# Earlier streaming and accumulation of the attention-gate modulation groups (16 to 18) around the query/key/value projections

A Trainium2 kernel in raw Bass, reviewed for correctness before it was run.

## The reference

~~~python
import jax, jax.numpy as jnp
from jax import lax
import numpy as np
D_MODEL = 2048
BATCH = 1
SEQ = 256
DEPTH = 1
CTX_LEN = 256
GRID_W = 64
MLA_HEADS = 8
QK_NOPE_DIM = 128
QK_ROPE_DIM = 64
V_HEAD_DIM = 128
Q_LORA_RANK = 512
KV_LORA_RANK = 256
MLA_WIDTH = MLA_HEADS * V_HEAD_DIM
ATTN_SCALE = (QK_NOPE_DIM + QK_ROPE_DIM) ** -0.5
ROPE_BASE = 10000.0
Q_BLOCK = 128
CONV_WIDTH = D_MODEL - MLA_WIDTH
CONV_K = 3
Q_END = Q_LORA_RANK
KV_END = Q_END + KV_LORA_RANK
KR_END = KV_END + QK_ROPE_DIM
IN_COLS = KR_END + 3 * CONV_WIDTH
N_EXPERTS = 32
N_EXPERT_GROUPS = 4
TOPK_GROUPS = 2
TOP_K = 4
EXPERT_FF = 256
SHARED_FF = 512
ROUTED_SCALE = 2.5
N_MOD = 6
NORM_EPS = 1e-6
kernel_name = "hybrid_mla_shortconv_moe_dit_block"
def rmsnorm(x, g):
    xf = x.astype(jnp.float32)
    y = xf * lax.rsqrt(jnp.mean(xf * xf, axis=-1, keepdims=True) + NORM_EPS)
    return (y * g.astype(jnp.float32)).astype(x.dtype)
def modulated_norm(x, g, shift, scale):
    return rmsnorm(x, g) * (1 + scale) + shift
def axial_rope_tables(rows):
    row = jnp.repeat(jnp.arange(rows, dtype=jnp.float32), GRID_W)
    col = jnp.tile(jnp.arange(GRID_W, dtype=jnp.float32), rows)
    nf = QK_ROPE_DIM // 4
    inv = ROPE_BASE ** (-jnp.arange(nf, dtype=jnp.float32) / nf)
    ang = jnp.concatenate([row[:, None] * inv, col[:, None] * inv], axis=-1)
    return jnp.cos(ang), jnp.sin(ang)
def apply_axial_rope(x, cos, sin):
    bshape = (cos.shape[0],) + (1,) * (x.ndim - 3) + (cos.shape[-1],)
    cos = cos.reshape(bshape).astype(x.dtype)
    sin = sin.reshape(bshape).astype(x.dtype)
    nf = QK_ROPE_DIM // 4
    half = QK_ROPE_DIM // 2
    def rot(v, cs, sn):
        v1, v2 = v[..., :nf], v[..., nf:]
        return jnp.concatenate([v1 * cs - v2 * sn, v2 * cs + v1 * sn], axis=-1)
    return jnp.concatenate([rot(x[..., :half], cos[..., :nf], sin[..., :nf]),
                            rot(x[..., half:], cos[..., nf:], sin[..., nf:])], axis=-1)
def mla_query(q_a, p, rope):
    q = rmsnorm(q_a, p["q_a_norm"]) @ p["w_q_b"]
    q = q.reshape(q.shape[:-1] + (MLA_HEADS, QK_NOPE_DIM + QK_ROPE_DIM))
    qn, qr = q[..., :QK_NOPE_DIM], q[..., QK_NOPE_DIM:]
    if rope is not None:
        qr = apply_axial_rope(qr, *rope)
    return qn, qr
def mla_kv(kv_a, k_rope, p, rope):
    kv = rmsnorm(kv_a, p["kv_a_norm"]) @ p["w_kv_b"]
    kv = kv.reshape(kv.shape[:-1] + (MLA_HEADS, QK_NOPE_DIM + V_HEAD_DIM))
    kn, v = kv[..., :QK_NOPE_DIM], kv[..., QK_NOPE_DIM:]
    kr = apply_axial_rope(k_rope, *rope) if rope is not None else k_rope
    return kn, kr, v
def mla_attention(qn, qr, kn, kr, v):
    b, n = qn.shape[0], qn.shape[1]
    nb = n // Q_BLOCK
    def block(q):
        qn_b, qr_b = q
        s = (jnp.einsum("bqhd,bkhd->bhqk", qn_b, kn)
             + jnp.einsum("bqhr,bkr->bhqk", qr_b, kr)) * ATTN_SCALE
        pr = jax.nn.softmax(s.astype(jnp.float32), axis=-1).astype(v.dtype)
        return jnp.einsum("bhqk,bkhd->bqhd", pr, v)
    qn_blocks = qn.reshape(b, nb, Q_BLOCK, MLA_HEADS, QK_NOPE_DIM).swapaxes(0, 1)
    qr_blocks = qr.reshape(b, nb, Q_BLOCK, MLA_HEADS, QK_ROPE_DIM).swapaxes(0, 1)
    o = lax.map(block, (qn_blocks, qr_blocks))
    return o.swapaxes(0, 1).reshape(b, n, MLA_WIDTH)
def gated_short_conv(g_b, g_c, h, w_conv):
    u = g_c * h
    y = lax.conv_general_dilated(u, w_conv[:, None, :], window_strides=(1,),
                                 padding=((CONV_K // 2, CONV_K // 2),),
                                 dimension_numbers=("NWC", "WIO", "NWC"),
                                 feature_group_count=CONV_WIDTH)
    return g_b * y
def merge_head_groups(o_mla, o_conv, p):
    o = jnp.concatenate([rmsnorm(o_mla, p["o_norm_mla"]), rmsnorm(o_conv, p["o_norm_conv"])], axis=-1)
    return o @ p["w_out"]
def route(xf, w_router, bias):
    t = xf.shape[0]
    s = jax.nn.sigmoid((xf @ w_router).astype(jnp.float32))
    sel = s + bias.astype(jnp.float32)
    grp = sel.reshape(t, N_EXPERT_GROUPS, N_EXPERTS // N_EXPERT_GROUPS)
    gscore = lax.top_k(grp, 2)[0].sum(-1)
    _, gidx = lax.top_k(gscore, TOPK_GROUPS)
    gmask = jax.nn.one_hot(gidx, N_EXPERT_GROUPS, dtype=jnp.float32).sum(-2) > 0
    emask = jnp.repeat(gmask, N_EXPERTS // N_EXPERT_GROUPS, axis=-1)
    _, idx = lax.top_k(jnp.where(emask, sel, -jnp.inf), TOP_K)
    w = jnp.take_along_axis(s, idx, axis=-1)
    w = w / jnp.sum(w, axis=-1, keepdims=True) * ROUTED_SCALE
    return idx, w
def moe_ffn(h, p):
    shp = h.shape
    xf = h.reshape(-1, shp[-1])
    idx, w = route(xf, p["w_router"], p["router_bias"])
    comb = jnp.sum(jax.nn.one_hot(idx, N_EXPERTS, dtype=jnp.float32) * w[..., None], axis=1)
    g = jnp.einsum("td,edf->tef", xf, p["w_exp_gate"])
    u = jnp.einsum("td,edf->tef", xf, p["w_exp_up"])
    a = jax.nn.silu(g) * u * comb[..., None].astype(xf.dtype)
    routed = jnp.einsum("tef,efd->td", a, p["w_exp_down"])
    shared = (jax.nn.silu(xf @ p["w_sh_gate"]) * (xf @ p["w_sh_up"])) @ p["w_sh_down"]
    return (routed + shared).reshape(shp)
def context_update(h_c, nc, kn_c, kr_c, v_c, mods_c, p):
    _, _, ga_c, sf_c, scf_c, gf_c = mods_c
    w_in = p["w_in"]
    qn_c, qr_c = mla_query(nc @ w_in[:, :Q_END], p, None)
    o_mla = mla_attention(qn_c, qr_c, kn_c, kr_c, v_c)
    g_b, g_c, hh = jnp.split(nc @ w_in[:, KR_END:], 3, axis=-1)
    o_conv = gated_short_conv(g_b, g_c, hh, p["conv_w"])
    h_c = h_c + ga_c * merge_head_groups(o_mla, o_conv, p)
    return h_c + gf_c * moe_ffn(modulated_norm(h_c, p["ffn_norm"], sf_c, scf_c), p)
def setup_inputs(seed: int = 0) -> dict:
    key = jax.random.key(seed)
    ks = jax.random.split(key, 26)
    f32 = jnp.float32
    def nrm(k, shape, s):
        return jax.random.normal(k, shape, f32) * s
    def gain(k, shape):
        return 1.0 + 0.02 * jax.random.normal(k, shape, f32)
    d = D_MODEL
    return {
        "x": nrm(ks[0], (BATCH, SEQ, d), 1.0),
        "c": nrm(ks[1], (BATCH, d), 1.0),
        "ctx": nrm(ks[2], (BATCH, CTX_LEN, d), 1.0),
        "c_ctx": nrm(ks[3], (d,), 1.0),
        "w_mod": nrm(ks[4], (DEPTH, d, N_MOD * d), 0.5 * d ** -0.5),
        "b_mod": nrm(ks[5], (DEPTH, N_MOD * d), 0.02),
        "attn_norm": gain(ks[6], (DEPTH, d)),
        "w_in": nrm(ks[7], (DEPTH, d, IN_COLS), d ** -0.5),
        "q_a_norm": gain(ks[8], (DEPTH, Q_LORA_RANK)),
        "w_q_b": nrm(ks[9], (DEPTH, Q_LORA_RANK, MLA_HEADS * (QK_NOPE_DIM + QK_ROPE_DIM)), Q_LORA_RANK ** -0.5),
        "kv_a_norm": gain(ks[10], (DEPTH, KV_LORA_RANK)),
        "w_kv_b": nrm(ks[11], (DEPTH, KV_LORA_RANK, MLA_HEADS * (QK_NOPE_DIM + V_HEAD_DIM)), KV_LORA_RANK ** -0.5),
        "conv_w": nrm(ks[12], (DEPTH, CONV_K, CONV_WIDTH), CONV_K ** -0.5),
        "o_norm_mla": gain(ks[13], (DEPTH, MLA_WIDTH)),
        "o_norm_conv": gain(ks[14], (DEPTH, CONV_WIDTH)),
        "w_out": nrm(ks[15], (DEPTH, d, d), d ** -0.5),
        "ffn_norm": gain(ks[16], (DEPTH, d)),
        "w_router": nrm(ks[17], (DEPTH, d, N_EXPERTS), d ** -0.5),
        "router_bias": nrm(ks[18], (DEPTH, N_EXPERTS), 0.01),
        "w_exp_gate": nrm(ks[19], (DEPTH, N_EXPERTS, d, EXPERT_FF), d ** -0.5),
        "w_exp_up": nrm(ks[20], (DEPTH, N_EXPERTS, d, EXPERT_FF), d ** -0.5),
        "w_exp_down": nrm(ks[21], (DEPTH, N_EXPERTS, EXPERT_FF, d), EXPERT_FF ** -0.5),
        "w_sh_gate": nrm(ks[22], (DEPTH, d, SHARED_FF), d ** -0.5),
        "w_sh_up": nrm(ks[23], (DEPTH, d, SHARED_FF), d ** -0.5),
        "w_sh_down": nrm(ks[24], (DEPTH, SHARED_FF, d), SHARED_FF ** -0.5),
        "final_norm": gain(ks[25], (d,)),
    }
def reference(x, c, ctx, c_ctx, w_mod, b_mod, attn_norm, w_in, q_a_norm, w_q_b, kv_a_norm, w_kv_b,
              conv_w, o_norm_mla, o_norm_conv, w_out, ffn_norm, w_router, router_bias,
              w_exp_gate, w_exp_up, w_exp_down, w_sh_gate, w_sh_up, w_sh_down, final_norm):
    n_lat = x.shape[1]
    ROWS = n_lat // GRID_W
    rope = axial_rope_tables(ROWS)
    silu_c = jax.nn.silu(c)
    silu_cc = jax.nn.silu(c_ctx)[None, :]
    h_x, h_c = x, ctx
    for l in range(DEPTH):
        p = {"w_in": w_in[l], "q_a_norm": q_a_norm[l], "w_q_b": w_q_b[l], "kv_a_norm": kv_a_norm[l],
             "w_kv_b": w_kv_b[l], "conv_w": conv_w[l], "o_norm_mla": o_norm_mla[l],
             "o_norm_conv": o_norm_conv[l], "w_out": w_out[l], "ffn_norm": ffn_norm[l],
             "w_router": w_router[l], "router_bias": router_bias[l], "w_exp_gate": w_exp_gate[l],
             "w_exp_up": w_exp_up[l], "w_exp_down": w_exp_down[l], "w_sh_gate": w_sh_gate[l],
             "w_sh_up": w_sh_up[l], "w_sh_down": w_sh_down[l]}
        mods_x = jnp.split((silu_c @ w_mod[l] + b_mod[l])[:, None, :], N_MOD, axis=-1)
        mods_c = jnp.split((silu_cc @ w_mod[l] + b_mod[l])[:, None, :], N_MOD, axis=-1)
        sa_x, sca_x, ga_x, sf_x, scf_x, gf_x = mods_x
        nc = modulated_norm(h_c, attn_norm[l], mods_c[0], mods_c[1])
        pc = nc @ w_in[l][:, Q_END:KR_END]
        kn_c, kr_c, v_c = mla_kv(pc[..., :KV_LORA_RANK], pc[..., KV_LORA_RANK:], p, None)
        nx = modulated_norm(h_x, attn_norm[l], sa_x, sca_x)
        q_a, kv_a, k_rope, g_b, g_c, hh = jnp.split(
            nx @ w_in[l], [Q_END, KV_END, KR_END, KR_END + CONV_WIDTH, KR_END + 2 * CONV_WIDTH], axis=-1)
        qn, qr = mla_query(q_a, p, rope)
        kn_x, kr_x, v_x = mla_kv(kv_a, k_rope, p, rope)
        o_mla = mla_attention(qn, qr,
                              jnp.concatenate([kn_c, kn_x], axis=1),
                              jnp.concatenate([kr_c, kr_x], axis=1),
                              jnp.concatenate([v_c, v_x], axis=1))
        o_conv = gated_short_conv(g_b, g_c, hh, p["conv_w"])
        h_new = h_x + ga_x * merge_head_groups(o_mla, o_conv, p)
        h_new = h_new + gf_x * moe_ffn(modulated_norm(h_new, p["ffn_norm"], sf_x, scf_x), p)
        if l + 1 < DEPTH:
            h_c = context_update(h_c, nc, kn_c, kr_c, v_c, mods_c, p)
        h_x = h_new
    return rmsnorm(h_x, final_norm)
_drawn_inputs = setup_inputs
def setup_inputs(seed=0):
    import zlib
    import numpy as np
    out = dict(_drawn_inputs(seed))
    spreads = {}
    factors = {'attn_norm': 3.251,
     'q_a_norm': 7.341,
     'o_norm_mla': 3.425,
     'o_norm_conv': 3.056,
     'final_norm': 2.717}
    for name, (base, spread) in spreads.items():
        noise = np.random.default_rng([zlib.crc32(name.encode()), seed]).standard_normal(out[name].shape)
        drawn = base * np.exp(spread * noise) if base else spread * noise
        out[name] = __import__('jax').numpy.asarray(drawn.astype(out[name].dtype))
    for name, factor in factors.items():
        out[name] = (out[name] * factor).astype(out[name].dtype)
    return out
~~~

## The kernel before

This version passed the check below.

Parts that the change does not touch are left out, as marked.

~~~python
from contextlib import ExitStack
import numpy as np
import concourse.bass as bass
from concourse import mybir
from concourse.alu_op_type import AluOpType as ALU
ACT = mybir.ActivationFunctionType
AX = mybir.AxisListType
F32 = mybir.dt.float32
BF16 = mybir.dt.bfloat16
I32 = mybir.dt.int32
P = 128
D = 2048
T = 256
KC = D // P
HEADS, NOPE, ROPE, VD = 8, 128, 64, 128
QL, KVL = 512, 256
CW = D - HEADS * VD
KR0 = QL + KVL
CONV0 = KR0 + ROPE
NE, NG, FF = 32, 4, 256
EPS = 1e-6
SCALE = float(NOPE + ROPE) ** -0.5
GRID_W = 64
ROUTED_SCALE = 2.5
TOP_K = 4
UNITS = 12
BIG = 1e30
C_ID, C_ONE, C_ROTQ, C_DUP, C_ROTK = 0, 128, 256, 384, 512
C_COS, C_SIN, C_SUM4, C_TRI, C_LOW, C_HALF = 640, 896, 1152, 1184, 1312, 1328
C_TIE, C_BLK, C_EXP = 1329, 1361, 1365
C_CAP = 1366
NCONST = 1397
IOTA = 352
TILES = {"T": ((0, 32, 0), (32, 32, 0), (64, 32, 1), (96, 32, 2)), "P": ((0, 64, 0), (64, 64, 1)),
         "S": ((0, 32, 0), (32, 32, 0), (64, 32, 0), (96, 32, 1)), "over": ((0, 128, 0),)}
EXPERTS = {"T": 3, "P": 2, "S": 2, "over": 1}
ROOM = {"T": ((0, 64), (64, 32), (96, 32)), "P": ((0, 64), (64, 64)), "S": ((0, 96), (96, 32))}
PASSES = (("T", 0), ("T", 1), ("S", 0), ("T", 2), ("T", 3), ("P", 0), ("T", 4), ("T", 5), ("P", 1), ("T", 6), ("P", 2),
          ("T", 7))
DOWN = {4: 0, 6: 1, 7: 2, 9: 3}
BASES = [sum(6 * EXPERTS[kind] + (j in DOWN) for j, (kind, _) in enumerate(PASSES[:t])) for t in range(len(PASSES) + 1)]
PLACE = [2 * s + h for s in (0, 1, 2, 3, 0, 1, 2, 3, 0, 1, 4, 2, 3, 0, 1, 4, 2, 3, 0, 5) for h in range(2)]
for _ in range(40, BASES[-1]):
    PLACE.append(PLACE[-UNITS])
TURN = [PLACE[:j].count(PLACE[j]) for j in range(len(PLACE))]
BEFORE = [max(i for i in range(j) if PLACE[i] == PLACE[j]) if TURN[j] else None for j in range(len(PLACE))]
OVER = ((1, 0, 96, 2), (14, 1, 64, 2), (16, 15, 32, 1))
OVER_UNIT = BASES[-1] - 6
M_ANY, M_OVER, NMORE = 0, 1, NE
# ... lines 50 to 55 left out
V_AN, V_QN, V_KN, V_CW, V_OM, V_OC, V_FN = 0, 16, 20, 22, 46, 54, 62
NVEC = 78
# ... lines 58 to 89 left out
def block_kernel(nc, x, c, ctx_in, c_ctx, w_mod, b_mod, attn_norm, w_in, q_a_norm, w_q_b, kv_a_norm, w_kv_b,
                 conv_w, o_norm_mla, o_norm_conv, w_out, ffn_norm, w_router, router_bias,
                 w_exp_gate, w_exp_up, w_exp_down, w_sh_gate, w_sh_up, w_sh_down, final_norm, consts, out):
    with ExitStack() as stack:
        def sb(name, shape, dt=F32):
            return stack.enter_context(nc.sbuf_tensor(name, shape, dt))
        def sem(name):
            return stack.enter_context(nc.semaphore(name))
# ... lines 98 to 136 left out
        xs = slot[4].rearrange("p (t d) -> p t d", t=2)
        mslot = [ring[:, 3 * 4096 + 2048 * s:3 * 4096 + 2048 * (s + 1)].rearrange("p (k n) -> p k n", k=4)
                 for s in range(4)]
        aslot = [ring[:, 2048 * s:2048 * (s + 1)].rearrange("p (k n) -> p k n", k=4) for s in range(4)]
        oT = slot[5].rearrange("p (c t) -> p c t", c=KC)
        squ = kq[:, :]
# ... lines 143 to 145 left out
        RING = (5, 1, 3, 2, 4, 0)
# ... lines 147 to 155 left out
        WI = KR0 + ROPE
        WI_SEM = (2, 1, 0, 5)
# ... lines 158 to 161 left out
        EARLY_USES = [4, 4, 4, 3, 3, 4, 4] + [0] * 5
# ... lines 163 to 190 left out
        LAST = len(PASSES) - 1
        FREED = BASES[LAST] + 2 * EXPERTS[PASSES[LAST][0]]
# ... lines 193 to 222 left out
        ps = stack.enter_context(nc.psum_tensor("ps", [P, 8, 512], F32))
        LAT_BANKS, CTX_BANKS = (0, 2, 4), (1, 3, 5)
        BANKS_C, BANKS_H, BANKS_B = (1, 0), (2, 3), (4, 0)
        SCORE_BANK = (0, 1, 6, 7)
        SLOTS = HEADS
        HEAD_OF = [2 * (n // 4) + n % 2 for n in range(2 * HEADS)]
        SIDE_OF = [n % 4 // 2 for n in range(2 * HEADS)]
# ... lines 230 to 252 left out
        conv_full, gc_out, u_out, y_out = sem("conv_full"), sem("gc_out"), sem("u_out"), sem("y_out")
        mods_ready, acc_done, bias_in = sem("mods_ready"), sem("acc_done"), sem("bias_in")
        proj_full, proj_act, proj_dve = sem("proj_full"), sem("proj_act"), sem("proj_dve")
        rot_full, qr_ready = sem("rot_full"), sem("qr_ready")
# ... lines 257 to 261 left out
        pT_full, pT_out, o_full, o_out = sem("pT_full"), sem("pT_out"), sem("o_full"), sem("o_out")
        wo_half, wo_full, h_part = sem("wo_half"), sem("wo_full"), sem("h_part")
        hsq, xh_ready, xh_act, hT_full, hT_act, hT_dve = (sem("hsq"), sem("xh_ready"), sem("xh_act"), sem("hT_full"), sem("hT_act"),
                                                  sem("hT_dve"))
        split_act, split_ready = sem("split_act"), sem("split_ready")
        rt_full, rt_copied, rt_sig, mask_ready, rank_full, rank_ready = (
            sem("rt_full"), sem("rt_copied"), sem("rt_sig"), sem("mask_ready"), sem("rank_full"),
            sem("rank_ready"))
        order_ready = sem("order_ready")
        sh_gate, sh_up, sh_silu, sh_act, sh_down = (sem("sh_gate"), sem("sh_up"), sem("sh_silu"), sem("sh_act"),
                                                          sem("sh_down"))
        unit_in = [sem(f"unit_in{n}") for n in range(UNITS)]
        unit_used, iota_in = sem("unit_used"), sem("iota_in")
        over_in, over_sq, over_done, y_gate = sem("over_in"), sem("over_sq"), sem("over_done"), sem("y_gate")
        sort_in, sort_full, cols_in = sem("sort_in"), sem("sort_full"), sem("cols_in")
        pick_ready, pickw_ready, gx_full, gx_act, gx_dve, pickT_full, pickT_out = (
            sem("pick_ready"), sem("pickw_ready"), sem("gx_full"), sem("gx_act"), sem("gx_dve"), sem("pickT_full"),
            sem("pickT_out"))
        gu_full, silu_done, act_ready, actT_full, actT_out, dn_full, ye_out, sc_full, y_add = (
            sem("gu_full"), sem("silu_done"), sem("act_ready"), sem("actT_full"), sem("actT_out"), sem("dn_full"),
            sem("ye_out"), sem("sc_full"), sem("y_add"))
        sh_gated = sem("sh_gated")
        y_high, y_rest, y_mid, weight_ready = sem("y_high"), sem("y_rest"), sem("y_mid"), sem("weight_ready")
        mean_sq, root, mean_wide, root_wide = sem("mean_sq"), sem("root"), sem("mean_wide"), sem("root_wide")
        fin_h, fin_sq, fin_gain, fin_dve, fin_act, stored = (sem("fin_h"), sem("fin_sq"), sem("fin_gain"),
                                                             sem("fin_dve"), sem("fin_act"), sem("stored"))
        v_step = sem("v_step")
        wm = w_mod[0].rearrange("(c p) n -> p c n", p=P)
        wi = w_in[0].rearrange("(c p) n -> p c n", p=P)
        wq = w_q_b[0].rearrange("(c p) n -> p c n", p=P)
        wkv = w_kv_b[0].rearrange("(c p) n -> p c n", p=P)
        wo = w_out[0].rearrange("(c p) n -> p c n", p=P)
        wg = w_exp_gate[0].rearrange("e (q p j) n -> p e q (j n)", q=4, j=4)
        wu = w_exp_up[0].rearrange("e (q p j) n -> p e q (j n)", q=4, j=4)
        wd = w_exp_down[0].rearrange("e (c p) n -> p e c n", p=P)
        sg = w_sh_gate[0].rearrange("(q p j) n -> p q j n", q=4, j=4)
        su = w_sh_up[0].rearrange("(q p j) n -> p q j n", q=4, j=4)
        sd = w_sh_down[0].rearrange("(c p) n -> p c n", p=P)
        def k_of(s, k):
            return slot[s].rearrange("p (k n) -> p k n", k=k)
        def by_row(v, n):
            return v.rearrange("p (j c) -> p j c", c=n)
        def by_col(v):
            return v.rearrange("p (c j) -> p j c", j=4)
        FIRST = 0
        MOD_ORDER = [4, 5, 6, 2, 7, 3, 0, 1]
        SETS = 4
        LATE = 2
        W_OUT = [(n, half) for n in range(4) for half in (1, 0)]
        USES = 7
        WO_USE = [((2, 0, 1)[j % 3], USES + j // 3 + 1) for j in range(len(W_OUT))]
        ATT_GROUP, OUT_GROUP = 16, 20
        ACC_STEPS = (5, 5, 5, 5, 4, 4, 4, 0)
        SUM_IN = {4: 17, 7: 18}
        OUT_SUM_AT = {1: 19, 2: 20, 3: 21, }
        SH_UP = ((1, 10), (4, 1), (2, 11), (0, 11))
        block = stack.enter_context(nc.Block())
        @block.sync
        def _(sp):
            sp.dma_start(xres[:, :, :], x[0].rearrange("(t p) d -> p t d", p=P)).then_inc(x_in, 16)
            sp.dma_start(cst[:, :], consts[:, 0:NCONST]).then_inc(cst_in, 16)
            sp.dma_start(crow[0:KC, :], c.rearrange("b (c p) -> (b c) p", p=P)).then_inc(small_in, 16)
            sp.dma_start(crow[KC:2 * KC, :], c_ctx.rearrange("(c p) -> c p", p=P)).then_inc(small_in, 16)
            for at, src in ((V_AN, attn_norm[0]), (V_QN, q_a_norm[0]), (V_KN, kv_a_norm[0]), (V_OM, o_norm_mla[0]),
                            (V_OC, o_norm_conv[0]), (V_FN, ffn_norm[0])):
                n = src.shape[0] // P
                sp.dma_start(vrow[at:at + n, :], src.rearrange("(c p) -> c p", p=P)).then_inc(small_in, 16)
            sp.dma_start(vrow[V_CW:V_CW + 24, :], conv_w[0].rearrange("k (c p) -> (k c) p", p=P)).then_inc(small_in, 16)
            sp.dma_start(brow[0:96, :], b_mod[0].rearrange("(c p) -> c p", p=P)).then_inc(small_in, 16)
            sp.dma_start(ctxs, ctx_in[0].rearrange("(t p) d -> p t d", p=P)).then_inc(ctx_ld, 16)
            def load_in(s):
                for half in range(2 if s == 0 else 1):
                    ks = slice(2 * half, 2 * half + 2) if s == 0 else slice(0, 4)
                    sp.dma_start(wiq[s][:, ks, :], wi[:, 4 * s + ks.start:4 * s + ks.stop, 0:WI])\
                      .then_inc(w_full[WI_SEM[s]], 16)
            def mod_block(g, k, n):
                return wm[:, k:k + n, g * 512:g * 512 + 512]
            for s in range(2):
                sp.dma_start(k_of(s, 8), mod_block(MOD_ORDER[0], 8 * s, 8)).then_inc(w_full[s], 16)
            load_in(0)
            sp.dma_start(k_of(5, 8), mod_block(MOD_ORDER[1], 0, 8)).then_inc(w_full[5], 16)
            for q in (2, 3):
                sp.dma_start(early[q + 3], mod_block(MOD_ORDER[1], 4 * q, 4)).then_inc(unit_in[q + 3], 16)
            def wait_used(j):
                n, q = 2 + j // 4, j % 4
                if q == 3:
                    sp.wait_ge(mod_rows, n + 1)
                else:
                    sp.wait_ge(m_used, 3 * (n - 2) + q + 1)
            def load_early(n):
                for q in range(4):
                    j = 4 * (n - 2) + q
                    if j >= 7:
                        wait_used(j - 7)
                    elif j >= 5:
                        sp.wait_ge(mod_rows, 2)
                    elif j == 1:
                        sp.wait_ge(xT_full, KC)
                    sp.dma_start(early[j % 7], mod_block(MOD_ORDER[n], 4 * q, 4)).then_inc(unit_in[j % 7], 16)
            def load_group(n, g, slots_, freed=None):
                for q in range(4):
                    if freed:
                        freed(n, q)
                    sp.dma_start(slots_[q], wm[:, 4 * q:4 * q + 4, bass.ds(g * 512, 512)]).then_inc(m_full[q], 16)
            def freed_by_pe(n, q):
                wait_used((22, 23, 17, 18)[q])
            def freed_by_dve(n, q):
                sp.wait_ge(acc_done, 16 * (n - 9) + (4 * q + 4))
            sp.wait_ge(mod_rows, 1)
            load_in(1)
            load_early(2)
            load_in(2)
            load_early(3)
            load_early(4)
            load_in(3)
            for n in (5, 6, 7):
                load_early(n)
            def load_conv(i, s, col):
                sp.dma_start(k_of(s, KC), wi[:, :, bass.ds(col + i * 256, 256)]).then_inc(w_full[s], 16)
            sp.wait_ge(mod_rows, 7)
            load_conv(0, 0, CONV0 + CW)
            load_group(8, 12, mslot, freed_by_pe)
            sp.wait_ge(shift_full, 2)
            load_conv(0, 1, CONV0 + 2 * CW)
            load_group(9, 13, mslot, freed_by_dve)
            load_conv(0, 2, CONV0)
            with sp.Fori(1, 4) as i:
                sp.wait_ge(conv_full, 6 * i - 4)
                load_conv(i, 0, CONV0 + CW)
                load_group(2 * i + 8, 2 * i + 12, mslot, freed_by_dve)
                sp.wait_ge(conv_full, 6 * i - 2)
                load_conv(i, 1, CONV0 + 2 * CW)
                sp.wait_ge(conv_full, 6 * i)
                load_conv(i, 2, CONV0)
                load_group(2 * i + 9, 2 * i + 13, mslot, freed_by_dve)
            for at, src in ((bT2[:, 0:KC], b_mod[0, 3 * D:4 * D]), (bT2[:, KC:2 * KC], b_mod[0, 4 * D:5 * D]),
                            (fnT[:, :], ffn_norm[0])):
                sp.dma_start(at.rearrange("p (q j) -> p q j", q=4), src.rearrange("(q p j) -> p q j", q=4, j=4))\
                  .then_inc(cols_in, 16)
            for s in range(2):
                sp.wait_ge(conv_full, 20 + 2 * s)
                sp.dma_start(slot[s][:, 0:3072].rearrange("p (k n) -> p k n", k=4), wq[:, :, 768 * s:768 * s + 768])\
                  .then_inc(w_full[s], 16)
            sp.wait_ge(conv_full, 24)
            sp.dma_start(k_of(2, 2), wkv).then_inc(w_full[2], 16)
            sp.dma_start(wr[:, :, :].rearrange("p (q j) n -> p q (j n)", q=4),
                         w_router[0].rearrange("(q p j) n -> p q (j n)", q=4, j=4)).then_inc(router_in, 16)
            sp.dma_start(rb[:, :], router_bias.to_broadcast([P, NE])).then_inc(router_in, 16)
            def load_out(j):
                (n, half), (s, use) = W_OUT[j], WO_USE[j]
                if j >= 3:
                    sp.wait_ge(wo_full if j % 2 == 0 else wo_half, (j - 3) // 2 + 1)
                sp.dma_start(k_of(s, 8), wo[:, 8 * half:8 * half + 8, 512 * n:512 * n + 512]).then_inc(w_full[s], 16)
            sp.wait_ge(conv_full, 24)
            sp.dma_start(gaB, b_mod[:, 2 * D:3 * D].to_broadcast([P, D])).then_inc(bias_in, 16)
            sp.wait_ge(proj_full, 12)
            load_group(16, 8, aslot)
            load_group(17, 9, aslot, freed_by_dve)
            sp.wait_ge(proj_full, 28)
            sp.dma_start(gfB, b_mod[:, 5 * D:6 * D].to_broadcast([P, D])).then_inc(bias_in, 16)
            load_out(0)
            load_group(18, 10, aslot, freed_by_dve)
            sp.wait_ge(acc_done, 16 * 11)
            load_out(1)
            load_out(2)
            sp.wait_ge(score_full, 2 * HEADS)
            sp.dma_start(iota, consts[:, NCONST:NCONST + IOTA]).then_inc(iota_in, 16)
            sp.wait_ge(o_full, HEADS)
            load_group(19, 11, mslot)
            load_out(3)
            load_group(20, 20, mslot, freed_by_dve)
            load_out(4)
            load_group(21, 21, mslot, freed_by_dve)
            load_out(5)
            load_group(22, 22, mslot, freed_by_dve)
            load_out(6)
            load_out(7)
            load_group(23, 23, mslot, freed_by_dve)
            def load_shared_up(i, src, half):
                s = SH_UP[i][0]
                for q in range(4):
                    sp.dma_start(slot[s][:, 1024 * q:1024 * q + 1024].rearrange("p (j n) -> p j n", j=4),
                                 src[:, q, :, 256 * half:256 * half + 256]).then_inc(w_full[s], 16)
            sp.wait_ge(wo_full, 3)
            load_shared_up(0, sg, 0)
            sp.wait_ge(wo_half, 4)
            load_shared_up(2, su, 0)
            sp.wait_ge(acc_done, 16 * 16)
            load_shared_up(1, sg, 1)
            sp.wait_ge(wo_full, 5)
            load_shared_up(3, su, 1)
            def expert_at(r):
                return sp.value_load(order[0:1, r:r + 1], min_val=0, max_val=NE - 1)
            def load_gate_up(n, e, q):
                for g, src in ((0, wg), (1, wu)):
                    sp.dma_start(unit(n)[:, 1024 * g:1024 * g + 1024],
                                 src[:, bass.ds(e, 1), q, :].rearrange("p a x -> p (a x)")).then_inc(unit_in[PLACE[n]], 16)
            def load_down(n, e, h):
                for k in range(2):
                    sp.dma_start(unit(n)[:, 1024 * k:1024 * k + 1024],
                                 wd[:, bass.ds(e, 1), k, 1024 * h:1024 * h + 1024].rearrange("p a x -> p (a x)"))\
                      .then_inc(unit_in[PLACE[n]], 16)
            def load_shared_down(n, m):
                for c in range(2):
                    sp.dma_start(unit(n)[:, 1024 * c:1024 * c + 1024].rearrange("p (c n) -> p c n", c=2),
                                 sd[:, 2 * c:2 * c + 2, 512 * m:512 * m + 512]).then_inc(unit_in[PLACE[n]], 16)
            def first_room(s):
                if s == 1:
                    sp.wait_ge(sh_gate, 2)
                elif s == 3:
# ... lines 472 to 564 left out
        def _(pe):
# ... lines 566 to 579 left out
            def mod_sum(n):
                pe.wait_ge(acc_done, 16 * (n - 8) + 16)
                pe.wait_ge(modT_done, n)
            def mod_sum_cols(n, b):
# ... lines 584 to 590 left out
            def last_sums():
                for n in (22, 23):
                    pe.wait_ge(acc_done, 16 * (n - 8) + 16)
                    mm(ps[:, n - 16, :], ones, part[:, n % 2, :], True, True).then_inc(mod_cols, 1)
            def group_rows(n, bank):
# ... lines 596 to 814 left out
            pe.wait_ge(mean_wide, 3)
            mod_sum_wide(ATT_GROUP)
            for j in range(SLOTS):
                for n in (2 * j, 2 * j + 1):
# ... lines 819 to 827 left out
                if j + 2 < SLOTS:
                    scores(j + 2)
                if j in SUM_IN:
                    mod_sum_wide(SUM_IN[j])
                if j % 2:
                    head_values(j - 1)
# ... lines 834 to 1099 left out
        def _(sc):
# ... lines 1101 to 1139 left out
            for m in range(4):
                sc.wait_ge(q_full, m + 1)
                copy(q_raw[:, m, :], ps[:, m, 0:T]).then_inc(q_sq, 1)
            for n in (6, 7):
                rows_out(n, 7, n % 2, False)
            for n in range(2):
                sc.wait_ge(shift_full, n + 1)
                at, end, bank = ((0, QL, 2), (QL, WI, 3))[n]
                copy(shift_rows[:, at:end], ps[:, bank, 0:end - at]).then_inc(shift_out, 1)
            sc.wait_ge(shift_ready, LATE + 1)
            for m in range(4):
                sc.wait_ge(q_sq, m + 1)
                nc.scalar.activation(q_squ[:, T * m:T * m + T], q_raw[:, m, :], ACT.Square, bias=in_bias[:, m, 0:1])\
                    .then_inc(q_sq, 1)
            sc.wait_ge(kr_full, 1)
            for v in range(2):
                ins = nc.scalar.activation(krs[:, T * v:T * v + T], ps[:, 6, T * v:T * v + T], ACT.Identity,
                                           bias=in_bias[:, 6, v:v + 1])
            ins.then_inc(kr_sum, 1)
            def kv_square(m):
                sc.wait_ge(kv_full, m + 1)
                for v in range(2):
                    ins = nc.scalar.activation(squ[:, 1024 + 512 * m + T * v:1280 + 512 * m + T * v],
                                               ps[:, 4 + m, T * v:T * v + T], ACT.Square, bias=in_bias[:, 4 + m, v:v + 1])
                ins.then_inc(kv_sq, 1)
            wide = [0]
            def square_root(v):
                wide[0] += 1
                sc.wait_ge(mean_wide, wide[0])
                nc.scalar.activation(v, v, ACT.Sqrt).then_inc(root_wide, 1)
            kv_square(0)
            kv_square(1)
            square_root(rowq)
            square_root(rowkv)
            with sc.Fori(0, 4) as i:
                sc.wait_ge(modT_done, 2 * i + 8)
                for m in range(2):
                    sc.wait_ge(conv_full, 6 * i + m + 1)
                    copy(gcs[:, m, :], ps[:, BANKS_C[m], 0:T]).then_inc(gc_out, 1)
            for j in range(0, 28, 2):
                sc.wait_ge(proj_full, j + 1)
                bank = ps[:, j % 4, :]
                if j < 12:
                    s, n = j // 6, j % 6
                    if n == 4:
                        dst, src = qnT[:, 4 * s + 2, :], bank[:, 0:T]
                    else:
                        p = 2 * s + n // 2
                        if p >= 2:
                            sc.wait_ge(qr_ready, p - 1)
                        dst, src = qraw[:, p % 2, :], bank[:, 0:T]
                elif j < 20:
                    dst, src = knT[:, j - 12, :], bank
                else:
                    t, n = (j - 20) // 2, j % 2
                    dst, src = vtok[:, t, 512 * n:512 * n + 512], bank
                copy(dst, src).then_inc(proj_act, 1)
                for k in {10: (0, 1), 12: (2, 3), 14: (4,), 16: (5,), 18: (6, 7)}.get(j, ()):
                    if k == 0:
                        sc.wait_ge(y_out, 8)
                    nc.scalar.activation(sqr[:, k, :], oT[:, 8 + k, :], ACT.Square).then_inc(csq, 1)
                if j == 26:
                    square_root(rconv)
            def exponentials(n):
                b = n % 4
                sc.wait_ge(neg_max, n // 2 + 1)
                if n >= 4:
                    sc.wait_ge(pT_full, n - 3)
                nc.scalar.activation(prob[b], ps[:, SCORE_BANK[b], :], ACT.Exp, bias=negmax[:, b:b + 1],
                                     scale=SCALE, accum_out=rowsum[:, b:b + 1]).then_inc(exp_done, 1)
            def head_square(h):
                sc.wait_ge(o_out, h + 1)
                nc.scalar.activation(sqr[:, h, :], oT[:, h, :], ACT.Square).then_inc(msq, 1)
            sc.wait_ge(csq_used, 1)
            def scale(n):
                b = n % 4
                sc.wait_ge(inv_ready, n + 1)
                nc.scalar.activation(prob[b], prob[b], ACT.Identity, scale=inverse[:, b:b + 1]).then_inc(p_ready, 1)
            def probs_out(n):
                h, side = HEAD_OF[n], SIDE_OF[n]
                sc.wait_ge(pT_full, n + 1)
                if h >= 2:
                    sc.wait_ge(o_full, h - 1)
                copy(pT[:, h % 2, :, 128 * side:128 * side + 128],
                     ps[:, 2 + n % 2, :].rearrange("p (k q) -> p k q", k=4)).then_inc(pT_out, 1)
            exponentials(0)
            exponentials(1)
            scale(0)
            scale(1)
            for j in range(SLOTS):
                ahead = j + 1 < SLOTS
                probs_out(2 * j)
                if ahead:
                    exponentials(2 * j + 2)
                    exponentials(2 * j + 3)
                probs_out(2 * j + 1)
                if ahead:
                    scale(2 * j + 2)
                    scale(2 * j + 3)
                if j >= 2:
                    head_square(j - 2)
            head_square(HEADS - 2)
            head_square(HEADS - 1)
            square_root(rmla)
            for n in range(4):
# ... lines 1245 to 1359 left out
        def _(ve):
            V = nc.vector
# ... lines 1362 to 1391 left out
            def cols_out(n, g, bank=5):
                ve.wait_ge(mod_cols, n + 1)
                V.tensor_reduce(modT[:, bass.ds(4 * g, 4), :],
                                ps[:, bank, :].rearrange("p (c q r) -> p c r q", c=4, q=4)[:, :, 0:2, :], AX.X, ALU.add)\
                    .then_inc(modT_done, 1)
            def accumulate(n, b, slots_=mslot, quarters=range(4), ks=range(4), by_feature=False):
                acc = part[:, b, :]
                for q in quarters:
# ... lines 1400 to 1403 left out
                    for k in ks:
# ... lines 1405 to 1407 left out
                        else:
                            ve.wait_ge(acc_done, 16 * (n - 8) + (4 * q + k))
                            out_, w_, acc_ = acc, w, acc
                            if by_feature and q == k == 3:
                                out_, w_, acc_ = (by_row(sorted_part[:, b, :], 128).rearrange("p j c -> p c j"),
                                                  w.rearrange("p (c j) -> p c j", j=4), acc.rearrange("p (c j) -> p c j", j=4))
                            ins = V.scalar_tensor_tensor(out=out_, in0=w_, scalar=scale, in1=acc_, op0=ALU.mult,
                                                         op1=ALU.add)
                        ins.then_inc(acc_done, 1)
            def sum_out(n, g):
                ve.wait_ge(mod_cols, n + 1)
                V.tensor_copy(modT[:, bass.ds(4 * g, 4), 0:1], ps[:, 5, 0:4].unsqueeze(2)).then_inc(modT_done, 1)
            def gate_out(n, bank=5):
                gate, m = (gaB, n - ATT_GROUP) if n < OUT_GROUP else (gfB, n - OUT_GROUP)
                chunk = gate[:, 512 * m:512 * m + 512]
                ve.wait_ge(bias_in, 32)
# ... lines 1424 to 1461 left out
            for s in range(LATE):
# ... lines 1463 to 1465 left out
                for k in range(4 * s, 4 * s + 4):
                    V.tensor_scalar(nT[:, k, 0:T], nT[:, k, 0:T], shift_cols[:, k, 0:1], None, ALU.add).then_inc(nT_shift, 1)
            accumulate(8, 0, by_feature=True)
            ve.wait_ge(shift_full, 3)
            V.tensor_copy(tiny[:, 16:28], ps[:, 7, 384:396])
# ... lines 1471 to 1483 left out
            kv_gain(1)
            accumulate(9, 1, by_feature=True)
            ve.wait_ge(stat_full, 1)
            ve.wait_ge(kr_mm, 1)
# ... lines 1488 to 1498 left out
            ve.wait_ge(stat_full, 2)
            rsqrt_wide(rowkv, ps[:, 4, :], KVL)
            ve.wait_ge(kv_out, 2)
            for m in range(2):
                ins = V.tensor_tensor(kvT[:, m, :], kvT[:, m, :], rowkv, ALU.mult)
            ins.then_inc(kv_ready, 1)
            base, LINKS = steps[0], 3
            def conv_rows(i):
                def tap(j, m):
                    return vecT[:, bass.ds(V_CW + 8 * j + m + 2 * i, 1)]
                for m in range(2):
                    ve.wait_ge(conv_full, 6 * i + 3 + m)
                    ve.wait_ge(gc_out, 2 * i + m + 1)
                    V.tensor_tensor(upad[:, m, 1:T + 1], ps[:, 2 + m, 0:T], gcs[:, m, :], ALU.mult).then_inc(u_out, 1)
                ve.wait_ge(u_out, 2 * i + 2)
                for m in range(2):
                    ins = V.tensor_scalar(ycv[:, m, :], upad[:, m, 1:T + 1], tap(1, m), None, ALU.mult)
                ins.then_inc(v_step, 1)
                ve.wait_ge(v_step, 3 * i + base + 1)
                for j in (0, 2):
                    for m in range(2):
                        ins = V.scalar_tensor_tensor(out=ycv[:, m, :], in0=upad[:, m, j:j + T], scalar=tap(j, m),
                                                     in1=ycv[:, m, :], op0=ALU.mult, op1=ALU.add)
                    ins.then_inc(v_step, 1)
                    ve.wait_ge(v_step, 3 * i + base + 2 + j // 2)
            def conv_products(i):
                sum_out(2 * i + 8, 2 * i + 12)
                for m in range(2):
                    ve.wait_ge(conv_full, 6 * i + 5 + m)
                    V.tensor_tensor(oT[:, bass.ds(8 + m + 2 * i, 1), :].rearrange("p a t -> p (a t)"), ps[:, BANKS_B[m], 0:T],
                                    ycv[:, m, :], ALU.mult).then_inc(y_out, 1)
                sum_out(2 * i + 9, 2 * i + 13)
            conv_rows(0)
            conv_products(0)
            with ve.Fori(1, 4) as i:
                accumulate(2 * i + 8, 0, by_feature=True)
                accumulate(2 * i + 9, 1, by_feature=True)
                conv_rows(i)
                conv_products(i)
            steps[0] += 4 * LINKS
            ve.wait_ge(modT_done, 16)
            ve.wait_ge(cols_in, 48)
            link(V.tensor_tensor(modT[:, 48:80, 0:1], modT[:, 48:80, 0:1], bT2[:, :].unsqueeze(2), ALU.add))
            V.scalar_tensor_tensor(out=amul2[:, :].rearrange("p (c a) -> p c a", a=1), in0=modT[:, 64:80, 0:1], scalar=1.0,
                                   in1=fnT[:, :].rearrange("p (c a) -> p c a", a=1),
                                   op0=ALU.add, op1=ALU.mult).then_inc(mods_ready, 1)
            def rope(p):
                ve.wait_ge(rot_full, p + 1)
                ve.wait_ge(proj_act, 3 * (p // 2) + p % 2 + 1)
                link(V.tensor_tensor(ycv[:, p % 2, :], ps[:, 6 + p % 2, 0:T], sinT, ALU.mult))
                link(V.tensor_tensor(qrT[:, p, :], qraw[:, p % 2, :], cosT, ALU.mult))
                V.tensor_tensor(qrT[:, p, :], qrT[:, p, :], ycv[:, p % 2, :], ALU.add).then_inc(qr_ready, 1)
            for j in range(1, 28, 2):
                ve.wait_ge(proj_full, j + 1)
                bank = ps[:, j % 4, :]
                if j < 12:
                    s, n = j // 6, j % 6
                    dst, src = qnT[:, 4 * s + {1: 0, 3: 1, 5: 3}[n], :], bank[:, 0:T]
                elif j < 20:
                    dst, src = knT[:, j - 12, :], bank
                else:
                    dst, src = vtok[:, (j - 20) // 2, 512:1024], bank
                V.tensor_copy(dst, src).then_inc(proj_dve, 1)
                if j in (5, 7, 11, 13):
                    rope({5: 0, 7: 1, 11: 2, 13: 3}[j])
                if j in (17, 19, 21, 23):
                    accumulate(ATT_GROUP, 0, aslot, ((j - 17) // 2,))
                if j == 25:
                    ve.wait_ge(csq_used, 1)
                    mean_square_wide(rconv, ps[:, 5, 0:T], CW)
            def maxima(j):
                ve.wait_ge(score_full, 2 * j + 2)
                b = 2 * j % 4
                link(V.tensor_reduce(rowmax[:, b:b + 2], ps[:, SCORE_BANK[b]:SCORE_BANK[b] + 2, :], AX.X, ALU.max))
                V.tensor_scalar(negmax[:, b:b + 2], rowmax[:, b:b + 2], -SCALE, None, ALU.mult).then_inc(neg_max, 1)
            def head_out(h):
                ve.wait_ge(o_full, h + 1)
                V.tensor_copy(oT[:, h, :], ps[:, 4, 0:T]).then_inc(o_out, 1)
            def invert(n):
                b = n % 4
                ve.wait_ge(exp_done, n + 1)
                if n >= 4:
                    ve.wait_ge(p_ready, n - 3)
                V.reciprocal(inverse[:, b:b + 1], rowsum[:, b:b + 1]).then_inc(inv_ready, 1)
            def accumulate_steps(first, count):
                for i in range(first, first + count):
                    accumulate(ATT_GROUP + 1 + i // 16, (i // 16 + 1) % 2, aslot, (i % 16 // 4,), (i % 4,))
            maxima(0)
            invert(0)
            invert(1)
            root_inverse_wide(rconv)
            done = 0
            for j in range(SLOTS):
                ahead, count = j + 1 < SLOTS, ACC_STEPS[j]
                if ahead:
                    maxima(j + 1)
                if j >= 2:
                    head_out(j - 2)
                accumulate_steps(done, min(count, 2))
                if ahead:
                    invert(2 * j + 2)
                    accumulate_steps(done + 2, min(count, 1))
                    invert(2 * j + 3)
                if count > 3:
                    accumulate_steps(done + 3, count - 3)
                done += count
                if j == 0:
                    gate_out(ATT_GROUP)
                elif j - 1 in SUM_IN:
                    gate_out(SUM_IN[j - 1])
                V.scalar_tensor_tensor(out=oT[:, 8 + j, :], in0=oT[:, 8 + j, :], scalar=vecT[:, V_OC + j:V_OC + j + 1],
                                       in1=rconv, op0=ALU.mult, op1=ALU.mult).then_inc(oc_ready, 1)
            gate_out(SUM_IN[SLOTS - 1])
            head_out(HEADS - 2)
            head_out(HEADS - 1)
            ve.wait_ge(msq_used, 1)
            rsqrt_wide(rmla, ps[:, 7, 0:T], HEADS * VD)
            for k in range(8):
                V.scalar_tensor_tensor(out=oT[:, k, :], in0=oT[:, k, :], scalar=vecT[:, V_OM + k:V_OM + k + 1],
                                       in1=rmla, op0=ALU.mult, op1=ALU.mult).then_inc(om_ready, 1)
            ve.wait_ge(modT_done, ATT_GROUP + 3)
            for n in range(4):
                for g in ((19, 20), (21,), (22,), (23,))[n]:
                    accumulate(g, g % 2)
                if n == 3:
                    ve.wait_ge(modT_done, OUT_GROUP)
                for t in range(2):
                    ve.wait_ge(wo_full, n + 1 + (t if n == 3 else 0))
                    tmp = nreg[:, 512 * t:512 * t + 512]
                    link(V.tensor_tensor(tmp, ps[:, 2 * (n % 2) + t, :], gaB[:, 512 * n:512 * n + 512], ALU.mult))
                    V.tensor_tensor(xres[:, t, 512 * n:512 * n + 512], xres[:, t, 512 * n:512 * n + 512], tmp, ALU.add)\
                        .then_inc(h_part, 1)
                for g in ((19, 20), (21,), (), ())[n]:
                    gate_out(g)
            ve.wait_ge(hsq, 8)
            link(V.tensor_reduce(stat[:, 8:10], hsum, AX.X, ALU.add))
            V.tensor_scalar(stat[:, 10:12], stat[:, 8:10], 1.0 / D, EPS, ALU.mult, ALU.add).then_inc(mean_sq, 1)
            roots[0] += 1
            ve.wait_ge(root, roots[0])
# ... lines 1638 to 1913 left out
_INS = ["x", "c", "ctx", "c_ctx", "w_mod", "b_mod", "attn_norm", "w_in", "q_a_norm", "w_q_b", "kv_a_norm", "w_kv_b",
        "conv_w", "o_norm_mla", "o_norm_conv", "w_out", "ffn_norm", "w_router", "router_bias",
        "w_exp_gate", "w_exp_up", "w_exp_down", "w_sh_gate", "w_sh_up", "w_sh_down", "final_norm"]
def kernel(**inputs):
# ... lines 1918 to 1922 left out
    args = [nc.dram_tensor(name, a.shape, F32, kind="ExternalInput").ap() for name, a in arrays.items()]
    args.append(nc.dram_tensor("out", (1, T, D), F32, kind="ExternalOutput").ap())
# ... lines 1925 to 1928 left out
~~~

## The change

The change takes attention-gate group 17 off the attention phase. Group 16 is streamed into `mslot` as soon as group 15 has left it, and is accumulated between the query projections. Group 17 then goes into `aslot` and is accumulated during the key and value projections, so only the sixteen steps of group 18 remain for the attention slots. The sum of group 17 moves up to slot 1, and ScalarE holds its first `knT` copy until group 16 has been consumed.

~~~diff
--- before.py
+++ after.py
@@ -310,10 +310,10 @@
         W_OUT = [(n, half) for n in range(4) for half in (1, 0)]
         USES = 7
         WO_USE = [((2, 0, 1)[j % 3], USES + j // 3 + 1) for j in range(len(W_OUT))]
         ATT_GROUP, OUT_GROUP = 16, 20
-        ACC_STEPS = (5, 5, 5, 5, 4, 4, 4, 0)
-        SUM_IN = {4: 17, 7: 18}
+        ACC_STEPS = (0, 4, 4, 4, 4, 0, 0, 0)
+        SUM_IN = {1: 17, 7: 18}
         OUT_SUM_AT = {1: 19, 2: 20, 3: 21, }
         SH_UP = ((1, 10), (4, 1), (2, 11), (0, 11))
         block = stack.enter_context(nc.Block())
         @block.sync
@@ -401,8 +401,9 @@
             for s in range(2):
                 sp.wait_ge(conv_full, 20 + 2 * s)
                 sp.dma_start(slot[s][:, 0:3072].rearrange("p (k n) -> p k n", k=4), wq[:, :, 768 * s:768 * s + 768])\
                   .then_inc(w_full[s], 16)
+            load_group(16, 8, mslot, freed_by_dve)
             sp.wait_ge(conv_full, 24)
             sp.dma_start(k_of(2, 2), wkv).then_inc(w_full[2], 16)
             sp.dma_start(wr[:, :, :].rearrange("p (q j) n -> p q (j n)", q=4),
                          w_router[0].rearrange("(q p j) n -> p q (j n)", q=4, j=4)).then_inc(router_in, 16)
@@ -414,10 +415,9 @@
                 sp.dma_start(k_of(s, 8), wo[:, 8 * half:8 * half + 8, 512 * n:512 * n + 512]).then_inc(w_full[s], 16)
             sp.wait_ge(conv_full, 24)
             sp.dma_start(gaB, b_mod[:, 2 * D:3 * D].to_broadcast([P, D])).then_inc(bias_in, 16)
             sp.wait_ge(proj_full, 12)
-            load_group(16, 8, aslot)
-            load_group(17, 9, aslot, freed_by_dve)
+            load_group(17, 9, aslot)
             sp.wait_ge(proj_full, 28)
             sp.dma_start(gfB, b_mod[:, 5 * D:6 * D].to_broadcast([P, D])).then_inc(bias_in, 16)
             load_out(0)
             load_group(18, 10, aslot, freed_by_dve)
@@ -1188,8 +1188,10 @@
                         if p >= 2:
                             sc.wait_ge(qr_ready, p - 1)
                         dst, src = qraw[:, p % 2, :], bank[:, 0:T]
                 elif j < 20:
+                    if j == 12:
+                        sc.wait_ge(acc_done, 16 * (ATT_GROUP - 8) + 16)
                     dst, src = knT[:, j - 12, :], bank
                 else:
                     t, n = (j - 20) // 2, j % 2
                     dst, src = vtok[:, t, 512 * n:512 * n + 512], bank
@@ -1547,8 +1549,9 @@
                 ve.wait_ge(proj_act, 3 * (p // 2) + p % 2 + 1)
                 link(V.tensor_tensor(ycv[:, p % 2, :], ps[:, 6 + p % 2, 0:T], sinT, ALU.mult))
                 link(V.tensor_tensor(qrT[:, p, :], qraw[:, p % 2, :], cosT, ALU.mult))
                 V.tensor_tensor(qrT[:, p, :], qrT[:, p, :], ycv[:, p % 2, :], ALU.add).then_inc(qr_ready, 1)
+            accumulate(ATT_GROUP, 0, mslot, (0,))
             for j in range(1, 28, 2):
                 ve.wait_ge(proj_full, j + 1)
                 bank = ps[:, j % 4, :]
                 if j < 12:
@@ -1560,10 +1563,12 @@
                     dst, src = vtok[:, (j - 20) // 2, 512:1024], bank
                 V.tensor_copy(dst, src).then_inc(proj_dve, 1)
                 if j in (5, 7, 11, 13):
                     rope({5: 0, 7: 1, 11: 2, 13: 3}[j])
+                if j in (1, 3, 7):
+                    accumulate(ATT_GROUP, 0, mslot, ({1: 1, 3: 2, 7: 3}[j],))
                 if j in (17, 19, 21, 23):
-                    accumulate(ATT_GROUP, 0, aslot, ((j - 17) // 2,))
+                    accumulate(ATT_GROUP + 1, 1, aslot, ((j - 17) // 2,))
                 if j == 25:
                     ve.wait_ge(csq_used, 1)
                     mean_square_wide(rconv, ps[:, 5, 0:T], CW)
             def maxima(j):
@@ -1581,9 +1586,9 @@
                     ve.wait_ge(p_ready, n - 3)
                 V.reciprocal(inverse[:, b:b + 1], rowsum[:, b:b + 1]).then_inc(inv_ready, 1)
             def accumulate_steps(first, count):
                 for i in range(first, first + count):
-                    accumulate(ATT_GROUP + 1 + i // 16, (i // 16 + 1) % 2, aslot, (i % 16 // 4,), (i % 4,))
+                    accumulate(ATT_GROUP + 2, 0, aslot, (i // 4,), (i % 4,))
             maxima(0)
             invert(0)
             invert(1)
             root_inverse_wide(rconv)
~~~

## The check

The check is the build for the chip, then a run in the instruction-level simulator with its race detector on. The run must end, and the outputs must be finite and agree with the reference within bounds. The ways it can end:

A. it passes
B. a data race: two accesses to the same memory (SBUF, PSUM or DRAM) that nothing orders, a PSUM bank conflict among them
C. a semaphore race: a wait that different increments can meet, or an increment or clear that is not ordered with a wait and can change what the wait sees
D. deadlock or hang: instructions wait on each other for ever, whether the build finds the cycle, the simulator stops, or the run times out
E. NaN or inf turns up in an output or on the way
F. wrong values: finite, but they differ from the reference by more than the check allows
G. a read of memory that was never written or still holds another tile's data, or an access out of bounds
H. the build refuses the kernel: no space, an operand or instruction that the hardware rules do not allow, or a check of the builder such as low-precision accumulation
I. the chip stops the program with an error

## The review, before the run

**Step counts.** `ACC_STEPS = (0, 4, 4, 4, 4, 0, 0, 0)` sums to 16. A count of 4 is issued as 2 + 1 + 1, and a count of 0 issues nothing. `accumulate(ATT_GROUP + 2, 0, aslot, (i // 4,), (i % 4,))` covers all (q, k). `acc_done` reaches 128 after group 15, then 144, 160 and 176. SP's `16 * 11` before `load_out(1)` still means group 18 is finished. Safe.

**`part`.** Group 16 uses half 0, which group 14 has left, because `sum_out` waited for its sum. Group 17 uses half 1, left by group 15. Group 18 rewrites half 0 from slot 1 on, after `gate_out(ATT_GROUP)` at slot 0, which should wait for the sum of group 16. Safe.

**Bank 5 and `SUM_IN`.** The sum of 17 is issued in PE slot 1 and its `gate_out` is in VE slot 2. The sum of 18 is in slot 7 and its `gate_out` follows the loop. Order 16, 17, 18 is kept, and no wait cycle appears. The old schedule used the same bank in the same phase.

**`mslot` data.** Group 16's quarter q waits for `acc_done >= 112 + 4q + 4`, which is the end of group 15's quarter q. `mslot` appears to be reused as `knT` and `vtok`. ScalarE's j = 12 copy waits for `acc_done >= 144`. VectorE's own `knT` copies start at j = 13, after its last group 16 step in program order. The hidden aliases of `qnT` and `qraw` cannot be confirmed; `squ = kq[:, :]` suggests that the query tile lives outside the ring.

**`aslot` data.** Group 17 overwrites the `wq` slots after `proj_full >= 12`, as group 16 did before. Safe.

**Deadlock.** SP issues group 16 before the `wkv` load and needs only group 15's accumulation. ScalarE's new wait needs VE's q = 3 accumulation after j = 7, which needs only loads already issued. No cycle.

**`m_full[q]`, the least trusted place.** `load_group` increments `m_full[q]` whichever slots it fills. Groups 16 and 17 therefore share the four semaphores although their buffers differ. Previously `load_group(17, 9, aslot, freed_by_dve)` waited until group 16's quarter had been consumed. Now `load_group(17, 9, aslot)` waits only for `proj_full >= 12`.

What that wait implies about VE can be counted. Projection j = 11 writes bank 3, last read by VE's copy at j = 7, so `proj_full = 12` implies `proj_dve >= 4`. Before that copy VE has passed the group 16 waits for q = 0 (before the loop), q = 1 (after j = 1) and q = 2 (after j = 3). Those three are ordered.

Quarter 3 is taken in `if j in (1, 3, 7)`, after the j = 7 copy and after `rope(1)`. The next VE signal behind it that PE would need is the j = 9 copy, `proj_dve = 5`, which gates j = 13 and not j = 11. PE waits on `qr_ready` do not help, since `rope(1)` also precedes the q = 3 wait.

So SP may issue group 17's quarter 3 while VE has not passed its group 16 wait on `m_full[3]`, with a presumed threshold of 144. Two 16-count DMAs can then be in flight on one semaphore: group 16 raises it from 128 to 144 and group 17 from 144 to 160. Nothing makes SP learn that the first has landed.

The Trainium skill's page "DMA: Bandwidth & Descriptors" says that DMAs from one issuer do not complete in order, and that two in flight on one semaphore can satisfy a wait with mixed increments. Keeping one `m_full` per quarter on a single queue shows that the design relies on this rule. In practice group 16 has probably landed by then, but a detector that works from ordering should object.

**Numerics.** Arithmetic and order within each group are unchanged.

Chances: A 0.23, B 0.08, C 0.60, D 0.03, E 0.01, F 0.02, G 0.01, H 0.01, I 0.01.

Forecast: C

## The result

The version failed with a semaphore race.

~~~text
SemaphoreRace: SP (I-275) increments semaphore 114:m_full3 from 144 to 160 and is not ordered after DVE (I-9123)'s wait for it >= 144, which can be met by SP (I-264) (incremented it to 144) and also by this update: on hardware the wait may pass after either.
~~~

## The repair

A later version passed the same check. Against the failing version:

~~~diff
--- before.py
+++ after.py
@@ -410,18 +410,19 @@
             sp.dma_start(rb[:, :], router_bias.to_broadcast([P, NE])).then_inc(router_in, 16)
             def load_out(j):
                 (n, half), (s, use) = W_OUT[j], WO_USE[j]
                 if j >= 3:
                     sp.wait_ge(wo_full if j % 2 == 0 else wo_half, (j - 3) // 2 + 1)
                 sp.dma_start(k_of(s, 8), wo[:, 8 * half:8 * half + 8, 512 * n:512 * n + 512]).then_inc(w_full[s], 16)
             sp.wait_ge(conv_full, 24)
             sp.dma_start(gaB, b_mod[:, 2 * D:3 * D].to_broadcast([P, D])).then_inc(bias_in, 16)
             sp.wait_ge(proj_full, 12)
+            sp.wait_ge(acc_done, 16 * (16 - 8) + 16)
             load_group(17, 9, aslot)
             sp.wait_ge(proj_full, 28)
             sp.dma_start(gfB, b_mod[:, 5 * D:6 * D].to_broadcast([P, D])).then_inc(bias_in, 16)
             load_out(0)
             load_group(18, 10, aslot, freed_by_dve)
             sp.wait_ge(acc_done, 16 * 11)
             load_out(1)
             load_out(2)
             sp.wait_ge(score_full, 2 * HEADS)
~~~

## Why

`load_group` raises `m_full[q]` by 16 for quarter q of every group, whichever buffer it fills. Group 8 is the first, so group 16 is the ninth and takes each counter from 128 to 144. Group 17 takes it to 160. These are the numbers in the message: SP (I-264) raised `m_full3` to 144, SP (I-275) raises it from 144 to 160, and the disturbed wait is VectorE's wait for at least 144. By this count that wait belongs to quarter 3 of group 16; its own line inside `accumulate` is left out above.

Before the change, `load_group(17, 9, aslot, freed_by_dve)` made SP wait for `acc_done >= 144` before issuing quarter 3 of group 17. That wait protected `aslot`, which groups 16 and 17 shared. It also kept SP from touching `m_full[3]` until VectorE had passed its wait for group 16.

The change moved group 16 to `mslot`, so the buffer reason went away, and the call became `load_group(17, 9, aslot)`. The semaphores stayed shared. Between the two loads SP now waits for `conv_full >= 24`, which says nothing of group 16, and then for `proj_full >= 12`.

In the old code a bare load after that wait was enough for group 16. All of group 15's accumulations precede VectorE's projection loop, so VectorE's progress in the loop implied them. In the new code most of group 16 is accumulated inside the loop:

- Quarter 0 comes before the loop, and quarters 1 and 2 after the copies of j = 1 and j = 3.
- Quarter 3 comes after the copy of j = 7 and `rope(1)`.
- Projection j = 11 reuses bank 3, which VectorE empties at j = 7. So by the banks `proj_full >= 12` implies the copy of j = 7, but not the quarter 3 wait behind it.

SP may therefore issue quarter 3 of group 17 while VectorE has not yet passed its wait for 144. Either increment, or a mixture of both, can then satisfy that wait. PE's own wait lines are left out, so the bank argument is inferred. The tool naming quarter 3 agrees with it.

The repair is one line: `sp.wait_ge(acc_done, 16 * (16 - 8) + 16)`. The value is 144, which VectorE signals with the last of group 16's sixteen steps. Every `m_full[q]` wait of group 16 stands before that step in VectorE's program, so all four increments of group 17 are now ordered after them.

This is a cure and does not merely silence the check: after that point no increment of `m_full[q]` from group 16 or earlier can still be outstanding. It cannot block for ever. VectorE's quarter 3 step comes after the copy of j = 7 and `rope(1)`, nothing in the printed code makes these need a load that SP issues later, and the repaired version passed.

Putting `freed_by_dve` back on the call would order each quarter separately, with 144 again for quarter 3 (not run).

ScalarE's new wait on the same count at j = 12 orders ScalarE's `knT` copy and gives SP nothing before it loads group 17. `ACC_STEPS`, `SUM_IN` and the renumbered `accumulate_steps` have no part in the fault. The message covers one semaphore. That quarters 0 to 2 were already ordered in the failing version rests on the bank count.

## On a chip

It could do harm: the Trainium skill's page "DMA: Bandwidth & Descriptors" says that a DMA's increments come from up to sixteen engines that finish independently, and that two DMAs in flight on one semaphore can meet a wait before the first has fully landed. VectorE could then accumulate part of `mslot[3]` before group 16's rows arrive, giving a wrong attention gate with no error. Group 16 is issued well ahead, so this needs a late transfer; no chip run is shown.

## The review in hindsight

The review named the fault, the semaphore, the quarter and the values 128, 144 and 160. The deciding step was to ask what the remaining wait proves about VectorE, not whether the buffers differ: "`proj_full = 12` implies `proj_dve >= 4`", set against quarter 3 being taken "after the j = 7 copy and after `rope(1)`". That separated three ordered quarters from one unordered quarter, and the tool named that one.

It also closed the tempting way out, that `qr_ready` might carry the order, by noting that `rope(1)` precedes the quarter 3 wait too. It rightly did not let the likelihood that group 16 "has probably landed by then" count as ordering.

## What to carry to other kernels

When two loads stop sharing a buffer and the later one's "buffer is free" wait is dropped, check whether that wait also kept the later load's semaphore increment behind an earlier consumer's wait on the same semaphore. If a remaining wait on another engine's progress is meant to replace it, find the consumer's last wait in its program order and count whether that progress lies beyond it. Work moved into a pipelined loop can fall behind a signal that used to cover it. Per the Trainium skill, two DMAs in flight on one semaphore can meet a wait meant for the first alone, and each in-flight buffer should have its own semaphore; here the repair was an ordering wait between the two.
